# A change to a kernel

A Trainium2 kernel in raw Bass. Each change is traced through the code before it is run; then its result is given, and at the end why.

## The inputs

From the reference program:

~~~python
D_MODEL = 1024
BATCH = 1
SEQ = 1024
DEPTH = 1
CHUNK = 64
EPS = 1e-6
MLA_HEADS = 8
Q_RANK = 256
KV_RANK = 128
QK_NOPE = 64
QK_ROPE = 32
V_HEAD = 64
MLA_WIDTH = MLA_HEADS * V_HEAD
ROPE_THETA = 10000.0
Q_BLOCK = 128
SGU_GROUPS = 8
SGU_GROUP_DIM = 64
SGU_WIDTH = SGU_GROUPS * SGU_GROUP_DIM
SGU_LEN = 128
N_BRANCH = 2
N_GROUPS = 4
EXPERTS_PER_GROUP = 8
N_EXPERTS = N_GROUPS * EXPERTS_PER_GROUP
TOP_K = 2
D_EXPERT = 256
MOE_BLOCK = 128
SPLIT_POINTS = [Q_RANK, Q_RANK + KV_RANK, Q_RANK + KV_RANK + QK_ROPE,
                Q_RANK + KV_RANK + QK_ROPE + 2 * SGU_WIDTH]
IN_COLS = Q_RANK + KV_RANK + QK_ROPE + 2 * SGU_WIDTH + N_BRANCH * D_MODEL
kernel_name = "hybrid_mla_gmlp_hiermoe_block"
~~~

The reference program's inputs, by name, type and shape:

~~~text
x: float32 [1, 1024, 1024]
positions: int32 [1, 1024]
g_attn_norm: float32 [1, 1024]
w_in: float32 [1, 1024, 3488]
g_cq: float32 [1, 256]
w_uq: float32 [1, 256, 768]
g_ckv: float32 [1, 128]
w_uk: float32 [1, 128, 512]
w_uv: float32 [1, 128, 512]
w_o_attn: float32 [1, 512, 1024]
sgu_gain: float32 [1, 512]
sgu_bias: float32 [1, 512]
w_spatial: float32 [1, 8, 128, 128]
b_spatial: float32 [1, 8, 128]
w_o_sgu: float32 [1, 512, 1024]
w_out: float32 [1, 1024, 1024]
g_ffn_norm: float32 [1, 1024]
w_router_group: float32 [1, 1024, 4]
b_router_group: float32 [1, 4]
w_router_expert: float32 [1, 4, 1024, 8]
b_router_expert: float32 [1, 4, 8]
w_exp_gate: float32 [1, 32, 1024, 256]
w_exp_up: float32 [1, 32, 1024, 256]
w_exp_down: float32 [1, 32, 256, 1024]
g_final: float32 [1024]
~~~

## The kernel

This version passes the check below. Parts that the changes do not touch are left out, as marked.

~~~python
from contextlib import ExitStack
import numpy as np
import concourse.bass as bass
from concourse import mybir
F32 = mybir.dt.float32
F32R = mybir.dt.float32r
BF16 = mybir.dt.bfloat16
I32 = mybir.dt.int32
U32 = mybir.dt.uint32
ALU = mybir.AluOpType
ACT = mybir.ActivationFunctionType
AX = mybir.AxisListType.X
P = 128
D = 1024
T = 1024
NT = T // P
KD = D // P
HALF = 512
EPS = 1e-6
HEADS, NOPE, ROPE, VH = 8, 64, 32, 64
# ... lines 21 to 24 left out
KS = SGU // P
CHUNK = 64
G, EPG = 4, 8
NE = G * EPG
# ... lines 29 to 34 stand in the diff
FAR = 8192.0
NONE = 2.0 * T
# ... lines 37 to 39 left out
C2 = float(np.float32(np.floor((TWO_PI - C1) * 2 ** 21) / 2 ** 21))
C3 = float(TWO_PI - C1 - C2)
# ... lines 42 to 63 left out
def build(nc, a, out, stop_after=None):
    base = 16512
    with ExitStack() as ctx:
        def at(name, kb, shape, dt):
            return nc.alloc_sbuf_tensor_at(name, shape, dt, offset=base + int(kb * KB))
        sems = {}
        def sem(name):
            if name not in sems:
                sems[name] = ctx.enter_context(nc.semaphore(name))
            return sems[name]
        ident = at("ident", 0, [P, P], F32)
        iota_row = at("iota_row", 0.5, [P, P], F32)
# ... lines 76 to 78 left out
        before = at("before", 2.25, [P, P], BF16)
        ones_b = at("ones_b", 2.5, [P, P], BF16)
        iota_col = at("iota_col", 2.75, [P, 1], F32)
# ... lines 82 to 89 left out
        lsum = at("lsum", 3.75, [P, NQ], F32)
        rl = at("rl", 4, [P, NQ], F32)
# ... lines 92 to 99 stand in the diff
        n_last = at("n_last", 5.6875, [1, 8], I32)
        raw = [at(f"raw{i}", 8 + 4 * i, [P, KD, P], F32) for i in range(3)]
        w_hi = [at(f"w_hi{i}", 20 + 8 * i, [P, KD, P], F32R) for i in range(3)]
        w_lo = [at(f"w_lo{i}", 24 + 8 * i, [P, KD, P], F32R) for i in range(3)]
        ht_hi = at("ht_hi", 44, [P, KD, T], F32R)
        ht_lo = at("ht_lo", 76, [P, KD, T], F32R)
        xin = [at(f"xin{i}", 108 + 4 * i, [P, D], F32) for i in range(4)]
# ... lines 107 to 154 left out
        wo_hi = at("wo_hi", 44, [P, KD, D], F32R)
        wo_lo = at("wo_lo", 76, [P, KD, D], F32R)
        mt_hi = [at(f"mt_hi{i}", 108 + 8 * i, [P, KD, P], F32R) for i in range(2)]
        mt_lo = [at(f"mt_lo{i}", 112 + 8 * i, [P, KD, P], F32R) for i in range(2)]
        xre = [at(f"xre{i}", 124 + 4 * i, [P, D], F32) for i in range(2)]
        x2 = at("x2", 132, [P, NT, D], F32)
# ... lines 161 to 187 stand in the diff
            r_at[0] += -(-n // 32) * 32 / KB
# ... lines 189 to 224 stand in the diff
        acc = [at(f"acc{i}", 80 + 4 * i, [P, D], F32) for i in range(2)]
        res = [at(f"res{i}", 88 + 4 * i, [P, D], F32) for i in range(NT)]
        junk3 = at("junk3", 120, [P, D], F32)
        ps = ctx.enter_context(nc.psum_tensor("ps", [P, 8, HALF], F32))
        h2_dram = nc.dram_tensor("h2_dram", [T, D], F32, kind="Internal").ap()
        y_dram = nc.dram_tensor("y_dram", [2 * T, D], F32, kind="Internal").ap()
# ... lines 231 to 276 left out
        def load_units(sp, lo, hi):
            for n in range(lo, hi):
                if n >= 3:
                    sp.wait_ge(sem("w_split"), n - 2)
                for dst, src in unit_loads(n):
                    sp.dma_start(dst, src).then_inc(sem(f"raw_full{n % 3}"), 16)
# ... lines 283 to 299 left out
        def piece(g, it, j, last=False):
# ... lines 301 to 310 left out
            eng.wait_ge(sem("blocks_ready"), 1)
# ... lines 312 to 328 left out
        def _(sp):
# ... lines 330 to 359 left out
            if "U" in on:
# ... lines 361 to 363 left out
                sp.dma_start(ln_g[:, :], a["sgu_gain"].to_broadcast([P, SGU])).then_inc(sem("ln_full"), 16)
                sp.wait_ge(sem("q_lo_ready"), 2 * HEADS)
                sp.dma_start(ln_b[:, :], a["sgu_bias"].to_broadcast([P, SGU])).then_inc(sem("ln_full"), 16)
                load_units(sp, NZ + 3, NZ + NU)
            if "M" in on:
# ... lines 369 to 372 left out
                for hh in range(2):
                    sp.dma_start(sp_b[64 * hh:64 * hh + 64, :, :],
                                 bs[:, hh].to_broadcast([64, KS, P])).then_inc(sem("spb_full"), 16)
                load_units(sp, NZ + NU + 1, NZ + NU + NM)
            if "W" in on:
# ... lines 378 to 390 left out
                sp.dma_start(b_rt[:, 0:G], a["b_router_group"].to_broadcast([P, G])).then_inc(rt, 16)
                sp.dma_start(b_rt[:, EPG:NR], a["b_router_expert"].rearrange("a g e -> a (g e)").to_broadcast([P, NE])).then_inc(rt, 16)
                sp.dma_start(g_col[:, :], a["g_ffn_norm"].rearrange("a (k p) -> p (a k)", p=P)).then_inc(rt, 16)
                sp.wait_ge(sem("mix_ready"), 2 * KD)
                sp.dma_start(g_ffn[:, :], a["g_ffn_norm"].to_broadcast([P, D])).then_inc(sem("gf_full"), 16)
                def load(g, it, j, last=False):
                    c, n = piece(g, it, j, last)
                    if isinstance(it, int):
                        src = j
                    else:
                        src = sp.value_load(blk_e[0:1, bass.ds(it * 4 + j, 1)], min_val=0, max_val=NE - 1)
                    wait(sp, "w_lo_ready", n - 5)
                    w_d = (wg_d, wu_d, wd_d)[g]
                    sp.dma_start(raw_e[c % 6][:, :], w_d[bass.ds(src, 1)].rearrange("e p n -> (e p) n")).then_inc(
                        sem(f"raw_e_full{c % 6}"), 16)
                for t in range(NT):
# ... lines 407 to 412 left out
                    if t == 3:
                        sp.wait_ge(sem("wo_split"), KD)
# ... lines 415 to 431 stand in the diff
                    if left(1):
                        load(2, it, j + 1, not left(2))
                    if left(3):
                        load(0, it, j + 3)
# ... lines 436 to 438 left out
            if "C" in on:
                sp.dma_start(g_fin[:, :], a["g_final"].rearrange("(a d) -> a d", a=1).to_broadcast([P, D])).then_inc(sem("g_full"), 16)
# ... lines 441 to 451 left out
        def _(pe):
# ... lines 453 to 499 left out
            if "A" in on:
# ... lines 501 to 523 left out
                def scores(s):
# ... lines 525 to 531 left out
                    for c in range(i // 4 + 1):
                        m = min(n - c * HALF, HALF)
                        dst = ps[:, 2 * (s % 2) + c, :]
# ... lines 535 to 562 left out
                def values(s):
# ... lines 564 to 569 left out
                    dst = ps[0:VH, 6, (i % 4) * P:(i % 4 + 1) * P]
# ... lines 571 to 684 left out
            if "W" in on:
                def transposes(t, ks):
                    pe.wait_ge(sem("x2_ready"), t + 1 + (ks[0] > 0))
                    pe.wait_ge(sem("h2t_ready"), t)
                    for k in ks:
                        mm = pe.transpose(ps[:, 4 + k // 4, (k % 4) * P:(k % 4) * P + P],
                                          x2[:, t, k * P:(k + 1) * P], ident[:, :])
                    mm.then_inc(sem("x2_tr"), 1)
                def router(t, ks):
                    pe.wait_ge(sem("h2t_ready"), t + 1 + (ks[0] > 0))
                    if ks[0] == 0:
                        pe.wait_ge(sem("wrt_ready"), 1)
                        if t >= 1:
                            pe.wait_ge(sem("logit_ready"), t)
                    for k in ks:
                        mm = pe.matmul(ps[:, 6, 0:NR], h2t[:, k, :], w_rt[:, k, :], start=(k == 0), stop=(k == KD - 1))
                    if ks[-1] == KD - 1:
                        mm.then_inc(sem("rt_done"), 1)
                def ranks(t):
                    pe.wait_ge(sem("oe_ready"), t + 1)
# ... lines 705 to 718 stand in the diff
                whole, front, back = range(KD), range(KD // 2), range(KD // 2, KD)
                for t in range(NT):
                    pe.wait_ge(sem("mt_lo_ready"), t + 1)
                    if t >= 2:
                        pe.wait_ge(sem("x2_ready"), t - 1)
                    for n in range(2 * KD):
                        k, c = divmod(n, 2) if t < LAST else (n % KD, n // KD)
                        if t == 0:
                            pe.wait_ge(sem("wo_split"), k + 1)
                        cs = slice(c * HALF, (c + 1) * HALF)
                        mm = mm3(pe, ps[:, 2 * (t % 2) + c, :], (mt_hi[t % 2][:, k, :], mt_lo[t % 2][:, k, :]),
                                 (wo_hi[:, k, cs], wo_lo[:, k, cs]), k == 0, k == KD - 1)
                        if t == LAST and n == KD - 1:
                            mm.then_inc(sem("out_done"), 1)
                        if n == 1 and t >= 2:
# ... lines 734 to 740 stand in the diff
                        if t == LAST:
                            if n == 10:
                                transposes(LAST, front)
# ... lines 744 to 752 stand in the diff
                ranks(LAST)
# ... lines 754 to 765 stand in the diff
                    wait(pe, "xst_ready", it * 4 + j)
                    v = xs[j % 4][:, :].rearrange("s (p k) -> s k p", k=KD)
                    for k in range(KD):
                        mm = pe.transpose(ps[:, k // 4, (k % 4) * P:(k % 4) * P + P], v[:, k, :], ident[:, :])
# ... lines 770 to 797 left out
                def expert(it, j, left):
# ... lines 799 to 801 left out
                    if left(1):
                        columns(1, it, j + 1)
# ... lines 804 to 811 stand in the diff
                columns(1, 0, 0)
                rows_in(0, 2)
                experts(pe, expert)
        @block.scalar
        def _(act):
# ... lines 817 to 822 left out
            for t in range(NT):
# ... lines 824 to 828 left out
                act.activation(std[:, t:t + 1], ssq[:, t:t + 1], ACT.Sqrt, scale=1.0 / D, bias=epst[:, :]).then_inc(sem("std_ready"), 1)
# ... lines 830 to 915 left out
            if "U" in on:
                act.wait_ge(sem("ot_lo_ready"), KS)
                for jj in range(2 * NU):
                    f, c = divmod(jj, 2)
                    act.wait_ge(sem("uv_done"), jj + 1)
                    dst = (v_t if f < KS else u_t)[:, f % KS, c * HALF:(c + 1) * HALF]
# ... lines 922 to 927 left out
            if "M" in on:
# ... lines 929 to 935 left out
                for f in range(KD):
                    for kind in range(2):
                        act.wait_ge(sem("unit_done"), 3 * f + kind + 1)
                        for c in range(2):
# ... lines 940 to 942 left out
                            dst = mix[:, f, cs] if kind == 0 else sig_b[c][:, :]
# ... lines 944 to 966 left out
                        act.wait_ge(sem("rt_done"), t)
# ... lines 968 to 976 left out
                        act.wait_ge(sem("out_done"), t + 1)
# ... lines 978 to 983 left out
                act.wait_ge(sem("rt_done"), t)
# ... lines 985 to 1022 left out
                act.wait_ge(sem("out_done"), NT + 1)
# ... lines 1024 to 1027 left out
                act.wait_ge(sem("ediff_ready"), 1)
# ... lines 1029 to 1047 left out
        def _(dve):
            steps = [0]
            def link(ins):
                steps[0] += 1
                ins.then_inc(sem("dve_step"), 1)
                dve.wait_ge(sem("dve_step"), steps[0])
# ... lines 1054 to 1202 left out
            if "U" in on:
# ... lines 1204 to 1208 left out
                for t in range(NT):
# ... lines 1210 to 1220 left out
                    dve.scalar_tensor_tensor(normed, normed, rstd[:, NT + t:NT + t + 1], ln_b[:, :], ALU.mult, ALU.add).then_inc(sem("ln_ready"), 1)
                vn_low(NT - 1)
            if "M" in on:
# ... lines 1224 to 1226 left out
                dve.tensor_tensor(sp_lo[:, :, :], ps[:, 6:8, :].rearrange("p b (g c) -> p (b g) c", c=P),
                                  sp_hi[:, :, :].bitcast(F32), ALU.subtract).then_inc(sem("sp_lo_ready"), 1)
                dve.wait_ge(sem("spb_full"), 32)
                def gate_u(t):
# ... lines 1231 to 1234 left out
                    for hh in range(2):
                        r = slice(64 * hh, 64 * hh + 64)
                        dve.tensor_tensor(s_f[r, :, :], src[r, :, hh, :], sp_b[r, :, :], ALU.add).then_inc(sem("s_read"), 1)
                    dve.wait_ge(sem("s_read"), 2 * t + 2)
                    dve.tensor_tensor(s_f, s_f, u_t[:, :, t * P:(t + 1) * P], ALU.mult).then_inc(sem("s_ready"), 1)
                def gate_low(t):
                    dve.wait_ge(sem("s_hi_ready"), t + 1)
                    dve.tensor_tensor(st_lo[:, t, :, :], st_f[:, t, :, :], st_hi[:, t, :, :].bitcast(F32),
                                      ALU.subtract).then_inc(sem("s_lo_ready"), 1)
# ... lines 1244 to 1247 left out
                def wo_low(k):
                    dve.wait_ge(sem("wo_hi_ready"), k + 1)
                    dve.tensor_tensor(wo_lo[:, k, :], raw[k % 3][:, :, :].rearrange("p a b -> p (a b)"),
                                      wo_hi[:, k, :].bitcast(F32), ALU.subtract).then_inc(sem("wo_split"), 1)
                for f in range(KD):
# ... lines 1253 to 1255 left out
                    for c in range(2):
# ... lines 1257 to 1263 left out
                        dve.tensor_tensor(mix[:, f, cs], ps[:, 4 + c, :], mix[:, f, cs], ALU.mult).then_inc(sem("mix_a_ready"), 1)
# ... lines 1265 to 1267 left out
                        dve.tensor_tensor(mix[:, f, cs], mix[:, f, cs], sig_b[c][:, :], ALU.add).then_inc(sem("mix_ready"), 1)
            if "W" in on:
                def mt_low(t):
                    dve.wait_ge(sem("mt_hi_ready"), t + 1)
                    dve.tensor_tensor(mt_lo[t % 2][:, :, :], mix[:, :, t * P:(t + 1) * P], mt_hi[t % 2][:, :, :].bitcast(F32),
                                      ALU.subtract).then_inc(sem("mt_lo_ready"), 1)
# ... lines 1274 to 1277 left out
                        mt_low(1)
                link(dve.memset(w_rt[:, :, G:EPG], 0.0))
# ... lines 1280 to 1288 stand in the diff
                def rows_out(t, c0, c1):
                    n = c1 - c0
                    dve.tensor_tensor(x2[:, t, c0 * HALF:c1 * HALF], ps[:, 2 * (t % 2) + c0:2 * (t % 2) + c1, :].rearrange("p b c -> p (b c)"),
                                      xre[t % 2][:, c0 * HALF:c1 * HALF], ALU.add).then_inc(sem("x2_ready"), 1)
                def normed(t):
# ... lines 1294 to 1297 left out
                    dve.scalar_tensor_tensor(h2[t % 2][:, :], x2[:, t, :], rstd[:, 8 + t:9 + t], g_ffn[:, :],
                                             ALU.mult, ALU.mult).then_inc(sem("h2_ready"), 1)
                def route(t):
                    dve.wait_ge(sem("rt_done"), t + 1)
                    dve.scalar_tensor_tensor(logit[:, t, :], ps[:, 6, 0:NR], rstd[:, 8 + t:9 + t], b_rt[:, :],
                                             ALU.mult, ALU.add).then_inc(sem("logit_ready"), 1)
                    dve.wait_ge(sem("logit_ready"), t + 1)
                    link(dve.max(g8[:, t, :], logit[:, t, 0:EPG]))
                    link(dve.max_index(gi[:, :], g8[:, t, :], logit[:, t, 0:EPG]))
                    link(dve.tensor_tensor(gne[:, :], iota_row[:, 0:G], gi[:, 0:1].to_broadcast([P, G]), ALU.not_equal))
                    link(dve.scalar_tensor_tensor(lmask[:, :].rearrange("p (g e) -> p g e", g=G),
                                                  gne[:, :].unsqueeze(2).to_broadcast([P, G, EPG]), -BIG,
# ... lines 1310 to 1344 stand in the diff
                dve.wait_ge(sem(f"xre_full{t % 2}"), 16 * (t // 2 + 1))
                rows_out(t, 0, 1)
                place(t - 1)
                dve.wait_ge(sem("half_sq_ready"), 1)
                dve.tensor_scalar(half_eps[:, :], half_sq[:, :], 1.0 / D, EPS, ALU.mult, ALU.add).then_inc(sem("half_eps_ready"), 1)
                dve.wait_ge(sem("out_done"), NT + 1)
                rows_out(t, 1, 2)
                normed(t)
                route(t)
# ... lines 1354 to 1361 stand in the diff
                    dve.wait_ge(sem("gexp_ready"), 1)
                    link(dve.tensor_reduce(ptop[:, :], ex[:, :, :], AX, ALU.add))
                    link(dve.reciprocal(ptop[:, :], ptop[:, :]))
                    dve.wait_ge(sem("gexp_ready"), 2)
                    link(dve.tensor_scalar(gatew[:, 0, :], gatew[:, 1, :], 1.0, None, ALU.add))
                    link(dve.reciprocal(gatew[:, 0, :], gatew[:, 0, :]))
# ... lines 1368 to 1413 stand in the diff
                    dve.wait_ge(sem("w_hi_ready"), n + 1)
                    dve.tensor_tensor(we_lo[c % 4][:, :], raw_e[c % 6][:, :], we_hi[c % 4][:, :].bitcast(F32), ALU.subtract).then_inc(sem("w_lo_ready"), 1)
                def rows_low(it, j):
                    dve.wait_ge(sem("xst_hi_ready"), it * 4 + (j + 1))
                    dve.tensor_tensor(xst_lo[j % 2][:, :, :], ps[:, 0:2, :].rearrange("p b (k c) -> p (b k) c", c=P),
                                      xst_hi[j % 2][:, :, :].bitcast(F32), ALU.subtract).then_inc(sem("xst_ready"), 1)
                def hidden(it, j):
                    dve.wait_ge(sem("sg_ready"), it * 4 + (j + 1))
                    wait(dve, "hid_tr", it * 4 + j)
                    dve.tensor_tensor(hid[:, :], ps[:, 2 + j % 2, DE:2 * DE], sg[:, :], ALU.mult).then_inc(sem("hid_ready"), 1)
                def hidden_low(it, j):
                    dve.wait_ge(sem("hidt_hi_ready"), it * 4 + (j + 1))
                    dve.tensor_tensor(hidt_lo[:, :, :].rearrange("p a b -> p (a b)"), ps[:, 4, 0:2 * P],
                                      hidt_hi[:, :, :].rearrange("p a b -> p (a b)").bitcast(F32), ALU.subtract).then_inc(sem("hidt_ready"), 1)
                def expert(it, j, left):
# ... lines 1429 to 1432 left out
                        hidden(it, j + 1)
                        low(2, it, j + 1, not left(2))
# ... lines 1435 to 1444 stand in the diff
                rows_low(0, 0)
                low(0, 0, 1)
# ... lines 1447 to 1454 left out
            if "C" in on:
                dve.wait_ge(sem("g_full"), 32)
                def combine(t):
# ... lines 1458 to 1462 left out
                    dve.scalar_tensor_tensor(acc[t % 2][:, :], yin[t][:, 1, :], gatew[:, 1, t:t + 1], acc[t % 2][:, :],
                                             ALU.mult, ALU.add).then_inc(sem("acc_ready"), 1)
                combine(0)
                for t in range(NT):
# ... lines 1467 to 1470 left out
                    dve.scalar_tensor_tensor(res[t][:, :], acc[t % 2][:, :], rstd[:, 16 + t:17 + t], g_fin[:, :],
                                             ALU.mult, ALU.mult).then_inc(sem("res_ready"), 1)
        @block.gpsimd
        def _(pool):
# ... lines 1475 to 1480 left out
            if "A" in on:
                def head_split(h):
# ... lines 1483 to 1486 left out
                    pool.tensor_tensor(h_lo[h % 2][:, :], h_raw[:, :], h_hi[h % 2][:, :].bitcast(F32),
                                       ALU.subtract).then_inc(sem("hw_split"), 1)
                def value_split(h):
# ... lines 1490 to 1492 left out
                    pool.tensor_tensor(v_lo[h % 2][:, :, :], head_values(h), v_hi[h % 2][:, :, :].bitcast(F32),
                                       ALU.subtract).then_inc(sem("v_split"), 1)
# ... lines 1495 to 1497 left out
                pool.tensor_tensor(wv_lo[:, :], wv_raw[:, :], wv_hi[:, :].bitcast(F32), ALU.subtract).then_inc(sem("wv_split"), 1)
                head_split(0)
                for h in range(HEADS):
                    for j in range(2):
                        pool.wait_ge(sem("q_hi_ready"), 2 * h + j + 1)
                        pool.tensor_tensor(q_lo[h % 2][:, j * HALF:(j + 1) * HALF], q_tmp[:, :],
                                           q_hi[h % 2][:, j * HALF:(j + 1) * HALF].bitcast(F32), ALU.subtract).then_inc(sem("q_lo_ready"), 1)
# ... lines 1505 to 1518 left out
            if "E" in on:
                x_copies, y_copies = pool.alloc_register("x_copies"), pool.alloc_register("y_copies")
                pool.reg_mov(x_copies, 0)
# ... lines 1522 to 1541 stand in the diff
                    pool.indirect_dma_start(y_dram, bass.IndirectOffsetOnAxis(ycol[j % 2][:, :], 0), y[j % 2][:, :], None,
# ... lines 1543 to 1563 stand in the diff
        "w_router_expert", "b_router_expert", "w_exp_gate", "w_exp_up", "w_exp_down", "g_final"]
def kernel(**inputs):
# ... lines 1566 to 1582 left out
~~~

## The check

Each version is built for the chip and then run in the instruction-level simulator with its race detector on. The run must end, and the outputs must be finite and agree with the reference within bounds. A version can fail by a data race, a semaphore race, a deadlock, NaN or inf, wrong values, a read of memory that it has not written, or a refusal by the build. The simulator fills memory that was never written with NaN and refuses most reads of bytes that still belong to an earlier tile.

## Change 1, to the kernel above

~~~diff
--- before.py
+++ after.py
@@ -29,6 +29,8 @@
 DE = 256
 NOVF = 15
 NBLK = 48
+LV = 8
+EMPTY = LV * NE
 NR = EPG + NE
 C_UV, C_GATE = QR + KVR + ROPE, QR + KVR + ROPE + 2 * SGU
 BIG = 1.0e30
@@ -92,8 +94,6 @@
         bnst = at("bnst", 4.25, [P, NT, 6], F32)
         bnag = at("bnag", 4.5, [P, NT, 2], F32)
         gatew = at("gatew", 4.75, [P, 2, NT], F32)
-        yidx = at("yidx", 5, [P, NBLK], U32)
-        xidx = at("xidx", 5.25, [P, NBLK], U32)
         xcol = [at(f"xcol{i}", 5.75 + i / 32, [P, 1], U32) for i in range(4)]
         ycol = [at(f"ycol{i}", 5.875 + i / 32, [P, 1], U32) for i in range(2)]
         blk_e = at("blk_e", 5.5, [1, NBLK], I32)
@@ -161,27 +161,37 @@
         h2 = [at(f"h2{i}", 164 + 4 * i, [P, D], F32) for i in range(2)]
         h2t = at("h2t", 40, [P, KD, P], F32)
         g_ffn = at("g_ffn", 36, [P, D], F32)
-        val = at("val", 2, [P, NT, 2, 2], F32)
+        val = at("val", 2, [P, NT, 2], F32)
+        steps_of_p = at("steps_of_p", 2.0625, [P, 8], F32)
         g8 = at("g8", 3.5, [P, NT, 8], F32)
         m8 = at("m8", 3.75, [P, NT, 8], F32)
-        rk = at("rk", 4, [P, 2, NT], F32)
         half_sq = at("half_sq", 4.125, [P, 1], F32)
         half_eps = at("half_eps", 4.15625, [P, 1], F32)
-        oe = at("oe", 6, [P, 2, NT, NE], F32)
+        blk_c = at("blk_c", 4.25, [1, NBLK], I32)
+        of_blk = at("of_blk", 5, [P, 2, NE], F32)
+        xidx = at("xidx", 6, [P, EMPTY + 1], U32)
+        yidx = at("yidx", 204, [P, EMPTY + 1], U32)
         w_rt = at("w_rt", 32, [P, KD, NR], F32)
         b_rt = at("b_rt", 33.25, [P, NR], F32)
         logit = at("logit", 33.5, [P, NT, NR], F32)
         g_col = at("g_col", 34.75, [P, KD], F32)
+        rk = at("rk", 34.8125, [P, 2], F32)
+        ob = at("ob", 34.84375, [P, 2], F32)
+        rr = at("rr", 34.875, [P, 2], F32)
         cum_b = at("cum_b", 35, [P, NT, NE], BF16)
         oe_b = [at(f"oe_b{i}", 35.5 + i / 16, [P, NE], BF16) for i in range(2)]
         gi = at("gi", 35.625, [P, 8], U32)
         ei = at("ei", 35.65625, [P, 8], U32)
         gne = at("gne", 35.6875, [P, G], F32)
-        lmask = at("lmask", 35.75, [P, NE], F32)
-        prod = at("prod", 204, [P, 2, NE], F32)
-        sel_b = [at(f"sel_b{i}", 204.25 + i / 2, [P, 2, 2, NE], F32R) for i in range(2)]
-        sel_a = [at(f"sel_a{i}", 205.25 + i, [P, 2, P], F32R) for i in range(2)]
-        r_at = [176.0]
+        above = at("above", 35.71875, [P, 2, 7], F32)
+        lmask = at("lmask", 35.78125, [P, NE], F32)
+        level = at("level", 35.90625, [P, 2, LV], F32)
+        prod = at("prod", 1.5, [P, 2, NE], F32)
+        oe = at("oe", 1.75, [P, 2, NE], F32)
+        oev = at("oev", 5.25, [P, 2, NE], F32)
+        sel_b = at("sel_b", 204, [P, 2, LV, NE], F32R)
+        sel_a = at("sel_a", 206, [P, 2, P], F32R)
+        r_at = [205.0625]
         def scratch(name, shape, dt=F32):
             n = int(np.prod(shape[1:])) * 4
             t = at(name, r_at[0], shape, dt)
@@ -189,36 +199,29 @@
             return t
         ex = scratch("ex", [P, NT, G])
         ptop = scratch("ptop", [P, NT])
-        over = at("over", 204, [P, NE, 7], F32)
+        over = scratch("over", [P, NE, 7])
         novf = scratch("novf", [P, NE])
         incl = scratch("incl", [P, NE])
         ostart = scratch("ostart", [P, NE])
-        steps_of_p = scratch("steps_of_p", [P, 8])
-        ovf = scratch("ovf", [1, 16])
+        not_in = scratch("not_in", [P, NE])
+        bprod = scratch("bprod", [P, 2, NE])
+        bsum = scratch("bsum", [P, 2])
         fours = scratch("fours", [1, 4])
         more = scratch("more", [1, 4])
         groups = scratch("groups", [1, 1])
-        osk = scratch("osk", [P, NT])
-        ob = scratch("ob", [P, NT])
-        none = scratch("none", [P, NT])
-        oblk = scratch("oblk", [P, NT])
-        orow = scratch("orow", [P, NT])
-        ovc = at("ovc", r_at[0], [1, 16, NE], F32)
-        oprod = scratch("oprod", [P, NT, NE])
-        is_blk = scratch("is_blk", [P, NT, 16])
-        osel_b = scratch("osel_b", [P, NT, 2, 16], F32R)
-        osel_a = at("osel_a", 172, [P, NT, P], F32R)
-        assert r_at[0] <= 180, r_at
-        raw_e = [at(f"raw_e{i}", 8 + 8 * i, [P, 2048], F32) for i in range(6)]
+        assert r_at[0] <= 207.875, r_at
+        tabf = at("tabf", 32, [P, EMPTY], F32)
+        past = at("past", 33, [P, EMPTY], F32)
+        raw_e = [at(f"raw_e{i}", (8, 16, 24, 172, 180, 188)[i], [P, 2048], F32) for i in range(6)]
         we_hi = [at(f"we_hi{i}", 56 + 16 * i, [P, 2048], F32R) for i in range(4)]
         we_lo = [at(f"we_lo{i}", 64 + 16 * i, [P, 2048], F32R) for i in range(4)]
-        xs = [at(f"xs{i}", (184, 188, 192, 196)[i], [P, D], F32) for i in range(4)]
-        xst_hi = [at(f"xst_hi{i}", (120, 180)[i], [P, KD, P], F32R) for i in range(2)]
-        xst_lo = [at(f"xst_lo{i}", (124, 128)[i], [P, KD, P], F32R) for i in range(2)]
-        sg = at("sg", 200, [P, DE], F32)
-        hid = at("hid", 201, [P, DE], F32)
-        hidt_hi = at("hidt_hi", 202, [P, 2, P], F32R)
-        hidt_lo = at("hidt_lo", 203, [P, 2, P], F32R)
+        xs = [at(f"xs{i}", (196, 200, 52, 40)[i], [P, D], F32) for i in range(4)]
+        xst_hi = [at(f"xst_hi{i}", (120, 44)[i], [P, KD, P], F32R) for i in range(2)]
+        xst_lo = [at(f"xst_lo{i}", (124, 48)[i], [P, KD, P], F32R) for i in range(2)]
+        sg = at("sg", 36, [P, DE], F32)
+        hid = at("hid", 37, [P, DE], F32)
+        hidt_hi = at("hidt_hi", 38, [P, 2, P], F32R)
+        hidt_lo = at("hidt_lo", 39, [P, 2, P], F32R)
         y = [at(f"y{i}", 164 + 4 * i, [P, D], F32) for i in range(2)]
         yin = [at(f"yin{i}", 8 + 8 * i, [P, 2, D], F32) for i in range(NT)]
         g_fin = at("g_fin", 72, [P, D], F32)
@@ -415,17 +418,14 @@
                         load(0, 0, 0)
                         load(1, 0, 0)
                         load(0, 0, 1)
+                    if t == NT - 2:
+                        sp.wait_ge(sem("mt_lo_ready"), NT)
+                        load(1, 0, 1)
+                        load(2, 0, 0)
+                        load(0, 0, 2)
                 sp.wait_ge(sem("h2_ready"), NT)
                 sp.dma_start(h2_dram[(NT - 1) * P:NT * P, :], h2[(NT - 1) % 2][:, :]).then_inc(sem(f"h2_stored{(NT - 1) % 2}"), 16)
             if "E" in on:
-                sp.wait_ge(sem("out_done"), NT + 1)
-                sp.wait_ge(sem("rt_done"), NT)
-                load(2, 0, 0)
-                load(0, 0, 2)
-                sp.wait_ge(sem("xs_full0"), 16)
-                sp.wait_ge(sem("ediff_ready"), 1)
-                sp.wait_ge(sem("totals_done"), 1)
-                load(1, 0, 1)
                 def expert(it, j, left):
                     if left(2):
                         load(1, it, j + 2)
@@ -705,14 +705,15 @@
                     if t:
                         pe.wait_ge(sem("sel_ready"), t)
                         pe.wait_ge(sem("cum_ready"), t)
-                    mm = pe.matmul(ps[:, 6, 128:128 + NE], before[:, :], oe_b[t % 2][:, :], start=True, stop=t == 0)
+                    dst = ps[:, 6 if t < NT - 2 else 0, 128:128 + NE]
+                    mm = pe.matmul(dst, before[:, :], oe_b[t % 2][:, :], start=True, stop=t == 0)
                     if t:
-                        mm = pe.matmul(ps[:, 6, 128:128 + NE], ones_b[:, :], cum_b[:, t, :], start=False, stop=True)
+                        mm = pe.matmul(dst, ones_b[:, :], cum_b[:, t, :], start=False, stop=True)
                     mm.then_inc(sem("rank_done"), 1)
                 def table(t):
                     pe.wait_ge(sem("sel_ready"), t + 1)
                     for k in range(2):
-                        mm = pe.matmul(ps[:, 7, 0:2 * NE], sel_a[t % 2][:, k, :], sel_b[t % 2][:, k, :, :].rearrange("p a e -> p (a e)"),
+                        mm = pe.matmul(ps[:, 7, 0:EMPTY], sel_a[:, k, :], sel_b[:, k, :, :].rearrange("p l e -> p (l e)"),
                                        start=t + k == 0, stop=t == NT - 1 and k == 1)
                     mm.then_inc(sem("sel_used"), 1)
                 LAST = NT - 1
@@ -734,7 +735,7 @@
                             ranks(t - 2)
                         if n == 3 and t >= 1:
                             transposes(t - 1, whole)
-                        if n == 5 and t >= 2:
+                        if n == 9 and t >= 2:
                             table(t - 2)
                         if n == 7 and t >= 1:
                             router(t - 1, whole)
@@ -744,9 +745,9 @@
                             if n == 12:
                                 ranks(LAST - 1)
                             if n == 14:
-                                table(LAST - 1)
                                 router(LAST, front)
                     mm.then_inc(sem("out_done"), 1)
+                table(LAST - 1)
                 transposes(LAST, back)
                 router(LAST, back)
             if "R" in on:
@@ -754,12 +755,10 @@
                 table(LAST)
                 pe.matmul(ps[:, 6, 64:64 + NE], ones_b[:, :], cum_b[:, LAST, :], start=True, stop=False)
                 pe.matmul(ps[:, 6, 64:64 + NE], ones_b[:, :], oe_b[LAST % 2][:, :], start=False, stop=True).then_inc(sem("totals_done"), 1)
-                def overflow_table(k):
-                    pe.wait_ge(sem("osel_ready"), k + 1)
-                    for t in range(NT):
-                        mm = pe.matmul(ps[:, 7, 64:96], osel_a[:, t, :], osel_b[:, t, :, :].rearrange("p a b -> p (a b)"),
-                                       start=t + k == 0, stop=t == NT - 1 and k == 1)
-                    mm.then_inc(sem("osel_used"), 1)
+                pe.wait_ge(sem("blocks_summed"), 1)
+                for i in range(2):
+                    mm = pe.transpose(ps[0:1, 6, 128 + i * P:128 + (i + 1) * P], bsum[:, i:i + 1], ident[:, :])
+                mm.then_inc(sem("blocks_turned"), 1)
             if "E" in on:
                 def rows_in(it, j):
                     pe.wait_ge(sem(f"xs_full{j % 4}"), (it + (j // 4 + 1)) * 16)
@@ -804,8 +803,6 @@
                     down(it, j, not left(1))
                     if left(3):
                         rows_in(it, j + 3)
-                    if isinstance(it, int) and j in (1, 2):
-                        overflow_table(j - 1)
                 rows_in(0, 0)
                 columns(0, 0, 0)
                 rows_in(0, 1)
@@ -1280,9 +1277,16 @@
                 link(dve.memset(b_rt[:, G:EPG], -BIG))
                 link(dve.memset(cum_b[:, 0, :], 0.0))
                 for k in range(2):
-                    for i in range(2):
-                        link(dve.tensor_scalar(val[:, :, k, i], iota_row[:, 0:NT], float(P), float(i * k * T) - NONE, ALU.mult, ALU.add))
-                link(dve.tensor_scalar(val[:, :, :, :], val[:, :, :, :], iota_col[:, :], None, ALU.add))
+                    link(dve.tensor_scalar(val[:, :, k], iota_row[:, 0:NT], float(P), float(k * T) - NONE, ALU.mult, ALU.add))
+                link(dve.tensor_scalar(val[:, :, :], val[:, :, :], iota_col[:, :], None, ALU.add))
+                link(dve.tensor_scalar(steps_of_p[:, 0:7], iota_row[:, 1:8], float(P), None, ALU.mult))
+                link(dve.tensor_copy(of_blk[:, 0, :], iota_row[:, 0:NE]))
+                link(dve.tensor_scalar(of_blk[:, 1, :], iota_row[:, 0:NE], float(NE - EMPTY), None, ALU.add))
+                link(dve.tensor_scalar(oev[:, 0, 0:1], iota_col[:, :], float(NE), None, ALU.mult))
+                link(dve.tensor_scalar(of_blk[:, 1, :], of_blk[:, 1, :], oev[:, 0, 0:1], None, ALU.add))
+                for b in (blk_e, blk_c):
+                    link(dve.tensor_copy(b[0:1, 0:NE], iota_row[0:1, 0:NE]))
+                link(dve.memset(xidx[:, EMPTY:EMPTY + 1], int(NONE)))
                 dve.wait_ge(sem("rt_full"), 128)
                 dve.tensor_tensor(w_rt[:, :, :], w_rt[:, :, :], g_col[:, :].unsqueeze(2).to_broadcast([P, KD, NR]),
                                   ALU.mult).then_inc(sem("wrt_ready"), 1)
@@ -1310,35 +1314,43 @@
                                                   logit[:, t, EPG:NR].rearrange("p (g e) -> p g e", g=G), ALU.mult, ALU.add))
                     link(dve.max(m8[:, t, :], lmask[:, :]))
                     link(dve.max_index(ei[:, :], m8[:, t, :], lmask[:, :]))
-                    link(dve.tensor_tensor(oe[:, :, t, :], iota_row[:, 0:NE].unsqueeze(1).to_broadcast([P, 2, NE]),
+                    link(dve.tensor_tensor(oe[:, :, :], iota_row[:, 0:NE].unsqueeze(1).to_broadcast([P, 2, NE]),
                                            ei[:, 0:2].unsqueeze(2).to_broadcast([P, 2, NE]), ALU.is_equal))
                     if t >= 2:
                         dve.wait_ge(sem("rank_done"), t - 1)
-                    dve.tensor_tensor(oe_b[t % 2][:, :], oe[:, 0, t, :], oe[:, 1, t, :], ALU.add).then_inc(sem("oe_ready"), 1)
+                    dve.tensor_tensor(oe_b[t % 2][:, :], oe[:, 0, :], oe[:, 1, :], ALU.add).then_inc(sem("oe_ready"), 1)
                     if t + 1 < NT:
                         dve.wait_ge(sem("oe_ready"), t + 1)
                         dve.tensor_tensor(cum_b[:, t + 1, :], cum_b[:, t, :], oe_b[t % 2][:, :], ALU.add).then_inc(sem("cum_ready"), 1)
                         dve.wait_ge(sem("cum_ready"), t + 1)
-                    if t >= 2:
-                        dve.wait_ge(sem("sel_used"), t - 1)
-                    link(dve.tensor_tensor(sel_b[t % 2][:, :, :, :], oe[:, :, t, :].unsqueeze(2).to_broadcast([P, 2, 2, NE]),
-                                           val[:, t, :, :].unsqueeze(3).to_broadcast([P, 2, 2, NE]), ALU.mult))
+                    link(dve.tensor_tensor(oev[:, :, :], oe[:, :, :], val[:, t, :].unsqueeze(2).to_broadcast([P, 2, NE]), ALU.mult))
                 def place(t):
                     dve.wait_ge(sem("rank_done"), t + 1)
-                    link(dve.tensor_tensor(prod[:, :, :], oe[:, :, t, :], ps[:, 6, 128:128 + NE].unsqueeze(1).to_broadcast([P, 2, NE]), ALU.mult))
-                    link(dve.tensor_reduce(rk[:, :, t], prod[:, :, :], AX, ALU.add))
-                    dve.tensor_tensor(sel_a[t % 2][:, :, :], iota_row[:, :].unsqueeze(1).to_broadcast([P, 2, P]),
-                                      rk[:, :, t].unsqueeze(2).to_broadcast([P, 2, P]), ALU.is_equal).then_inc(sem("sel_ready"), 1)
+                    counts = ps[:, 6 if t < NT - 2 else 0, 128:128 + NE]
+                    link(dve.tensor_tensor(prod[:, :, :], oe[:, :, :], counts.unsqueeze(1).to_broadcast([P, 2, NE]), ALU.mult))
+                    link(dve.tensor_reduce(rk[:, :], prod[:, :, :], AX, ALU.add))
+                    link(dve.tensor_tensor(above[:, :, :], rk[:, :].unsqueeze(2).to_broadcast([P, 2, 7]),
+                                           steps_of_p[:, 0:7].unsqueeze(1).to_broadcast([P, 2, 7]), ALU.is_ge))
+                    link(dve.tensor_reduce(ob[:, :], above[:, :, :], AX, ALU.add))
+                    link(dve.scalar_tensor_tensor(rr[:, :], ob[:, :], -float(P), rk[:, :], ALU.mult, ALU.add))
+                    link(dve.tensor_tensor(level[:, :, :], iota_row[:, 0:LV].unsqueeze(1).to_broadcast([P, 2, LV]),
+                                           ob[:, :].unsqueeze(2).to_broadcast([P, 2, LV]), ALU.is_equal))
+                    if t:
+                        dve.wait_ge(sem("sel_used"), t)
+                    link(dve.tensor_tensor(sel_b[:, :, :, :], level[:, :, :].unsqueeze(3).to_broadcast([P, 2, LV, NE]),
+                                           oev[:, :, :].unsqueeze(2).to_broadcast([P, 2, LV, NE]), ALU.mult))
+                    dve.tensor_tensor(sel_a[:, :, :], iota_row[:, :].unsqueeze(1).to_broadcast([P, 2, P]),
+                                      rr[:, :].unsqueeze(2).to_broadcast([P, 2, P]), ALU.is_equal).then_inc(sem("sel_ready"), 1)
                 dve.wait_ge(sem("gf_full"), 16)
                 for t in range(NT - 1):
                     dve.wait_ge(sem("out_done"), t + 1)
                     dve.wait_ge(sem(f"xre_full{t % 2}"), 16 * (t // 2 + 1))
                     rows_out(t, 0, 2)
+                    if t:
+                        place(t - 1)
                     normed(t)
                     if t + 2 < NT:
                         mt_low(t + 2)
-                    if t:
-                        place(t - 1)
                     route(t)
                 t = NT - 1
                 dve.wait_ge(sem("out_done"), NT)
@@ -1354,8 +1366,14 @@
                 place(t)
             if "R" in on:
                 dve.wait_ge(sem("sel_used"), NT)
-                dve.tensor_scalar(xidx[:, 0:NE], ps[:, 7, 0:NE], NONE, None, ALU.add).then_inc(sem("tab_read"), 1)
-                dve.tensor_scalar(yidx[:, 0:NE], ps[:, 7, NE:2 * NE], NONE, None, ALU.add).then_inc(sem("tab_read"), 1)
+                def table_part(c):
+                    link(dve.tensor_scalar(tabf[:, c], ps[:, 7, c], NONE, None, ALU.add))
+                    link(dve.tensor_scalar(past[:, c], tabf[:, c], float(T), -float(T), ALU.is_ge, ALU.mult))
+                    return dve.tensor_tensor(xidx[:, c], tabf[:, c], past[:, c], ALU.add)
+                primary = slice(0, NE)
+                link(dve.tensor_scalar(tabf[:, primary], ps[:, 7, primary], NONE, None, ALU.add))
+                link(dve.tensor_scalar(past[:, primary], tabf[:, primary], float(T), -float(T), ALU.is_ge, ALU.mult))
+                dve.tensor_tensor(xidx[:, primary], tabf[:, primary], past[:, primary], ALU.add).then_inc(sem("tab_read"), 1)
                 dve.tensor_tensor(ex[:, :, :], logit[:, :, 0:G], g8[:, :, 0:1].to_broadcast([P, NT, G]), ALU.subtract).then_inc(sem("gmax_ready"), 1)
                 dve.tensor_tensor(gatew[:, 1, :], m8[:, :, 1], m8[:, :, 0], ALU.subtract).then_inc(sem("ediff_ready"), 1)
                 def gates():
@@ -1368,46 +1386,31 @@
                     link(dve.tensor_tensor(gatew[:, 0, :], gatew[:, 0, :], ptop[:, :], ALU.mult))
                     link(dve.tensor_tensor(gatew[:, 1, :], gatew[:, 1, :], gatew[:, 0, :], ALU.mult))
                 def overflow_blocks():
-                    link(dve.tensor_scalar(steps_of_p[:, 0:7], iota_row[:, 1:8], float(P), None, ALU.mult))
+                    c = slice(NE, EMPTY)
+                    link(dve.tensor_scalar(tabf[:, c], ps[:, 7, c], NONE, None, ALU.add))
+                    link(dve.tensor_scalar(past[:, c], tabf[:, c], float(T), -float(T), ALU.is_ge, ALU.mult))
+                    link(dve.tensor_tensor(xidx[:, c], tabf[:, c], past[:, c], ALU.add))
+                    link(dve.tensor_copy(yidx[:, 0:EMPTY], tabf[:, :]))
+                    dve.memset(yidx[:, EMPTY:EMPTY + 1], int(NONE)).then_inc(sem("tab_read"), 1)
                     dve.wait_ge(sem("totals_done"), 1)
                     link(dve.tensor_tensor(over[:, :, :], ps[:, 6, 64:64 + NE].unsqueeze(2).to_broadcast([P, NE, 7]),
                                            steps_of_p[:, 0:7].unsqueeze(1).to_broadcast([P, NE, 7]), ALU.is_gt))
                     link(dve.tensor_reduce(novf[:, :], over[:, :, :], AX, ALU.add))
                     link(dve.tensor_tensor_scan(incl[:, :], ones[:, 0:NE], novf[:, :], 0.0, ALU.mult, ALU.add))
                     link(dve.tensor_tensor(ostart[:, :], incl[:, :], novf[:, :], ALU.subtract))
+                    link(dve.tensor_scalar(not_in[:, :], ostart[:, :], iota_col[:, :], None, ALU.is_le))
+                    link(dve.scalar_tensor_tensor(not_in[:, :], incl[:, :], iota_col[:, :], not_in[:, :], ALU.is_le, ALU.subtract))
+                    link(dve.scalar_tensor_tensor(of_blk[:, 1, :], ostart[:, :], -float(NE), of_blk[:, 1, :], ALU.mult, ALU.add))
+                    link(dve.tensor_tensor(bprod[:, :, :], of_blk[:, :, :], not_in[:, :].unsqueeze(1).to_broadcast([P, 2, NE]), ALU.mult))
+                    dve.tensor_reduce(bsum[:, :], bprod[:, :, :], AX, ALU.add).then_inc(sem("blocks_summed"), 1)
                     link(dve.tensor_scalar(fours[0:1, :], iota_row[0:1, 0:4], 4.0, None, ALU.mult))
                     link(dve.tensor_tensor(more[0:1, :], fours[0:1, :], incl[0:1, NE - 1:NE].to_broadcast([1, 4]), ALU.is_lt))
                     link(dve.tensor_reduce(groups[0:1, :], more[0:1, :], AX, ALU.add))
-                    link(dve.tensor_scalar(groups[0:1, :], groups[0:1, :], float(NE // 4 - 1), None, ALU.add))
-                    link(dve.tensor_copy(n_last[0:1, 0:1], groups[0:1, :]))
-                    link(dve.tensor_copy(blk_e[0:1, 0:NE], iota_row[0:1, 0:NE]))
-                    link(dve.tensor_tensor(ovc[0:1, :, :], incl[0:1, :].unsqueeze(1).to_broadcast([1, 16, NE]),
-                                           iota_row[0:1, 0:16].unsqueeze(2).to_broadcast([1, 16, NE]), ALU.is_le))
-                    link(dve.tensor_reduce(ovf[0:1, :], ovc[0:1, :, :], AX, ALU.add))
-                    link(dve.tensor_scalar(ovf[0:1, :], ovf[0:1, :], float(NE - 1), None, ALU.min))
-                    dve.tensor_copy(blk_e[0:1, NE:NBLK], ovf[0:1, :]).then_inc(sem("blocks_ready"), 1)
-                def overflow_rows(k):
-                    if k:
-                        dve.wait_ge(sem("osel_used"), k)
-                    link(dve.tensor_tensor(over[:, 0:NT, :], rk[:, k, :].unsqueeze(2).to_broadcast([P, NT, 7]),
-                                           steps_of_p[:, 0:7].unsqueeze(1).to_broadcast([P, NT, 7]), ALU.is_ge))
-                    link(dve.tensor_reduce(ob[:, :], over[:, 0:NT, :], AX, ALU.add))
-                    link(dve.tensor_tensor(oprod[:, :, :], oe[:, k, :, :], ostart[:, :].unsqueeze(1).to_broadcast([P, NT, NE]), ALU.mult))
-                    link(dve.tensor_reduce(osk[:, :], oprod[:, :, :], AX, ALU.add))
-                    link(dve.tensor_scalar(none[:, :], ob[:, :], 0.0, FAR, ALU.is_equal, ALU.mult))
-                    link(dve.scalar_tensor_tensor(oblk[:, :], ob[:, :], -1.0, osk[:, :], ALU.add, ALU.add))
-                    link(dve.tensor_tensor(oblk[:, :], oblk[:, :], none[:, :], ALU.add))
-                    link(dve.scalar_tensor_tensor(orow[:, :], ob[:, :], -float(P), rk[:, k, :], ALU.mult, ALU.add))
-                    link(dve.tensor_tensor(is_blk[:, :, :], iota_row[:, 0:16].unsqueeze(1).to_broadcast([P, NT, 16]),
-                                           oblk[:, :].unsqueeze(2).to_broadcast([P, NT, 16]), ALU.is_equal))
-                    link(dve.tensor_tensor(osel_b[:, :, :, :], is_blk[:, :, :].unsqueeze(2).to_broadcast([P, NT, 2, 16]),
-                                           val[:, :, k, :].unsqueeze(3).to_broadcast([P, NT, 2, 16]), ALU.mult))
-                    dve.tensor_tensor(osel_a[:, :, :], iota_row[:, :].unsqueeze(1).to_broadcast([P, NT, P]),
-                                      orow[:, :].unsqueeze(2).to_broadcast([P, NT, P]), ALU.is_equal).then_inc(sem("osel_ready"), 1)
-                def overflow_table():
-                    dve.wait_ge(sem("osel_used"), 2)
-                    dve.tensor_scalar(xidx[:, NE:NBLK], ps[:, 7, 64:80], NONE, None, ALU.add).then_inc(sem("tab_read"), 1)
-                    dve.tensor_scalar(yidx[:, NE:NBLK], ps[:, 7, 80:96], NONE, None, ALU.add).then_inc(sem("tab_read"), 1)
+                    link(dve.tensor_scalar(n_last[0:1, 0:1], groups[0:1, :], float(NE // 4 - 1), None, ALU.add))
+                    dve.wait_ge(sem("blocks_turned"), 1)
+                    link(dve.tensor_scalar(blk_e[0:1, NE:NBLK], ps[0:1, 6, 128:128 + 16], -1.0, None, ALU.mult))
+                    dve.tensor_scalar(blk_c[0:1, NE:NBLK], ps[0:1, 6, 256:256 + 16], -1.0, float(EMPTY), ALU.mult,
+                                      ALU.add).then_inc(sem("blocks_ready"), 1)
             if "E" in on:
                 def low(g, it, j, last=False):
                     c, n = piece(g, it, j, last)
@@ -1435,10 +1438,6 @@
                     if left(3):
                         low(0, it, j + 3)
                         rows_low(it, j + 3)
-                    if isinstance(it, int) and j < 2:
-                        overflow_rows(j)
-                    if isinstance(it, int) and j == 2:
-                        overflow_table()
                 low(0, 0, 0)
                 low(1, 0, 0)
                 overflow_blocks()
@@ -1522,20 +1521,23 @@
                 pool.reg_mov(y_copies, 0)
                 last_token, last_row = pool.to_reg(T - 1), pool.to_reg(2 * T - 1)
                 def column(it, j):
-                    return slice(j, j + 1) if isinstance(it, int) else bass.ds(it * 4 + j, 1)
+                    if isinstance(it, int):
+                        return slice(j, j + 1)
+                    return bass.ds(pool.value_load(blk_c[0:1, bass.ds(it * 4 + j, 1)], min_val=0, max_val=EMPTY), 1)
                 def rows_at(it, j, column):
                     pool.indirect_dma_start(xs[j % 4][:, :], None, h2_dram, bass.IndirectOffsetOnAxis(column, 0),
                                             bounds_check=last_token, oob_is_err=False).then_inc(sem(f"xs_full{j % 4}"), 16)
-                def gather(it, j):
-                    pool.tensor_copy(xcol[j % 4][:, :], xidx[:, column(it, j)]).then_inc(sem("xcol_ready"), 1)
+                def gather(it, j, c):
+                    pool.tensor_copy(xcol[j % 4][:, :], xidx[:, c]).then_inc(sem("xcol_ready"), 1)
                     pool.reg_add(x_copies, x_copies, 1)
                     pool.wait_ge(sem("tab_read"), 1)
                     pool.wait_ge(sem("xcol_ready"), x_copies)
                     rows_at(it, j, xcol[j % 4][:, :])
                 def scatter(it, j):
+                    c = column(it, j)
                     pool.wait_ge(sem("y_ready"), it * 4 + (j + 1))
                     wait(pool, f"y_sent{j % 2}", it * 32 + 8 * (j - j % 2))
-                    pool.tensor_copy(ycol[j % 2][:, :], yidx[:, column(it, j)]).then_inc(sem("ycol_ready"), 1)
+                    pool.tensor_copy(ycol[j % 2][:, :], yidx[:, c]).then_inc(sem("ycol_ready"), 1)
                     pool.reg_add(y_copies, y_copies, 1)
                     pool.wait_ge(sem("tab_read"), 2)
                     pool.wait_ge(sem("ycol_ready"), y_copies)
@@ -1543,21 +1545,26 @@
                                             bounds_check=last_row, oob_is_err=False).then_inc(sem(f"y_sent{j % 2}"), 16)
                 def expert(it, j, left):
                     if left(4):
+                        c = column(it, j + 4)
                         pool.wait_ge(sem("xs_tr"), it * 4 + (j + 1))
-                        gather(it, j + 4)
-                    if isinstance(it, int) and j == 3:
-                        pool.wait_ge(sem("tab_read"), 4)
+                        gather(it, j + 4, c)
                     scatter(it, j)
+                def clear(j):
+                    pool.memset(xs[j][:, :], 0.0).then_inc(sem("xs_clear"), 1)
+                    pool.wait_ge(sem("xs_clear"), j + 1)
                 pool.wait_ge(sem("mt_lo_ready"), NT)
-                for j in range(4):
-                    pool.memset(xs[j][:, :], 0.0).then_inc(sem("xs_clear"), 1)
-                pool.wait_ge(sem("xs_clear"), 4)
+                clear(0)
+                clear(1)
                 for i in range(2):
                     pool.wait_ge(sem(f"h2_stored{i}"), 16 * NT // 2)
                 pool.wait_ge(sem("tab_read"), 1)
                 for j in range(4):
+                    if j == 2:
+                        pool.wait_ge(sem("out_done"), NT + 1)
+                        pool.wait_ge(sem("rt_done"), NT)
+                    if j >= 2:
+                        clear(j)
                     rows_at(0, j, xidx[:, j:j + 1])
-                pool.wait_ge(sem("tab_read"), 2)
                 experts(pool, expert)
 _INS = ["x", "positions", "g_attn_norm", "w_in", "g_cq", "w_uq", "g_ckv", "w_uk", "w_uv", "w_o_attn", "sgu_gain",
         "sgu_bias", "w_spatial", "b_spatial", "w_o_sgu", "w_out", "g_ffn_norm", "w_router_group", "b_router_group",
~~~

### Trace

1. Hunks in order.
- Constants: LV=8, EMPTY=256.
- The old yidx and xidx at 5 and 5.25 go.
- Map: val, steps_of_p, blk_c, of_blk, xidx (257 columns at 6), yidx (204), rk/ob/rr/above/level, prod 1.5, oe 1.75, oev 5.25, single sel_b 204 and sel_a 206, scratch from 205.0625, tabf/past 32/33. raw_e 3..5 move to 172/180/188, xs to 196/200/52/40, xst 1 to 44/48, sg..hidt_lo to 36..39.
- SP: three loads move to t=6 behind `mt_lo_ready`.
- PE: ranks 6 and 7 go to bank 0, table is 256 columns of bank 7 at n=9, overflow_table goes, two transposes of bsum are added.
- DVE: set-up, route, place and overflow_blocks are rewritten; overflow_rows goes.
- Pool: columns come from blk_c, xs is cleared in two parts, the `tab_read` waits change.

2. Top of memory. Scratch bytes: ex 128, ptop 32, over 896, novf/incl/ostart/not_in 512, bprod 256, bsum/fours/more/groups 128; total 1952. It ends at 205.0625+1.90625=206.96875, under the asserted 207.875. yidx takes 1028 bytes and ends at 205.004, below scratch. Both overlie sel_b (204..206) and sel_a (206..207), which PE reads. The first writer, ex, follows `dve.wait_ge(sem("sel_used"), NT)`; count 8 comes from table(7). Closed.

3. Small tiles. of_blk ends at 5.25, oev at 5.5 where blk_e begins. above ends at 35.773, level at 35.969, before g_ffn at 36. blk_c covers exactly bnst's 192 bytes, and bnst's name belongs to the earlier norm. prod and oe cover 1.5..2.0. The lines at 76 to 78 that say what lived there, and where `ones` for the scan sits, are left out; this stays open.

4. tabf/past over w_rt and logit. The primary slice writes 32..32.125 and 33..33.125, inside w_rt, whose last read is router(7); route(7) waited `rt_done`. The wide slice writes past up to 34, over logit from 33.5. Is logit still needed? Its last read is `dve.tensor_tensor(ex...)`, earlier on the same queue (the Trainium skill's TensorE page calls the Vector queue strict FIFO), with linked waits after it. Closed.

5. Early loads. Steady order per j is (1,j+2), (2,j+1), (0,j+3); at j=-1 that is (1,1), (2,0), (0,2), the new order, hence slots 3, 4, 5 if piece counts that way (its body is left out). They land in 172..196. h2 ends at 172. The bytes above must be mix or free: the wait is `mt_lo_ready` 8, whose last subtraction reads mix, the same guard that Pool uses for xs. Does SP hang at t=6? mt_low(7) runs in DVE's iteration 5, after normed(5); it needs out_done and mt_hi, and no tile-7 xre. No cycle in the printed lines.

6. xs 2 and 3. 52..56 is wo_hi, 40..44 is h2t. Pool clears them after `out_done` 9 and `rt_done` 8, the last reads of both. xst_hi1/xst_lo1 in wo_hi follow PE work of stage E. sg/hid/hidt replace g_ffn, last read by normed(7), before place(7), `sel_ready` 8 and PE's table(7). Closed.

7. Single buffers. DVE iteration t runs rows_out(t), place(t-1), normed, mt_low, route(t). So oe and oev of t-1 are used before route(t) overwrites them; at the end place(6), route(7), place(7). place(t) waits `sel_used` t before sel_b and sel_a. Trips: place(1) needs table(0), at PE iteration 2, n=9, which needs place(0) from DVE iteration 1, which needs ranks(0) at PE iteration 2, n=1. place(6) needs table(5), PE iteration 7 n=9, before ranks(6) at n=12. place(7) needs table(6), after the out_done 9 increment; that waits sel_ready 7 from place(6), which DVE runs before waiting out_done 9. No cycle.

8. Banks. ranks(6) writes bank 0 with out tile 7 in banks 2 and 3; bank 0 held tile 6, read by rows_out(6) before route(6) gives oe_ready 7. ranks(7) waits sel_ready 7, so place(6) has read. place(7)'s read precedes sel_ready 8, table(7) and the first rows_in. For t below 6, place(t-1) reads bank 6 while router(t) may come: is there a bank conflict? No semaphore orders them. The read is the first DVE step after rows_out(t), once ranks(t-1) is done; router(t) must still wait for eight transposes and the ACT copy to h2t. The read now sits earlier than before, so the gap grows. This closes only by timing.

9. Table accumulation. Bank 7, 256 fp32 columns, start only at t=k=0; transposes use 4 and 5, router and ranks 6 or 0, so nothing clears bank 7's bits. Values are val, in -2048..-1, short integers; empty cells give 0+2048. Rank at most 1023 gives level at most 7. xidx: k=1 gives 1024+tok, minus 1024 is tok; empty gives 1024, above last_token 1023, skipped. yidx: empty 2048 is above 2047, skipped.

10. Block map. not_in becomes (incl<=p)-(ostart<=p), -1 only for the owner. of_blk 1 is e-224+32p-32·ostart, which is column-256. Negated sums give e, and bsum·(-1)+256 gives the column. Example: p=3, ostart=2, e=5: 5-224+96-64=-187; column 69=2·32+5, level 2, right for the second overflow block. With no owner: column 256, expert 0; xidx column 256 is memset to 2048. Index 256 is inside 257 columns.

11. PE turn. The transposes write [1,128] at bank 6 columns 128..384 from bsum [128,1]; the totals at 64..96 were read before `blocks_summed`. DVE reads partition 0 after `blocks_turned`. Stage E on PE needs rows_low(0,0), which DVE issues after overflow_blocks, so bank 6 stays quiet. Does the wait on blocks_summed deadlock? DVE first needs w_hi_ready 2; ACT's order in E is left out, but DVE's own low(0), low(1), rows_low order suggests ACT splits both first. totals_done precedes the PE wait.

12. scatter copies yidx before `wait_ge(tab_read, 2)`, and the earlier wait on 2 is gone. Is the first read ordered? y_ready 1 needs PE's stage E, which follows blocks_summed, which follows DVE's linked `tensor_copy(yidx...)`. Closed through PE. Column 256 is read only in dynamic trips, after scatter's wait on 2. The removed wait on 4 covered overflow columns; xidx is written there before `blocks_ready`, awaited at `eng.wait_ge(sem("blocks_ready"), 1)`. blk_c is the instruction that carries that increment.

13. Weighing. No fault follows from the printed lines. The riskiest new access is Pool's copy of yidx ahead of its own wait, closed by `pe.wait_ge(sem("blocks_summed"), 1)`. Left open: old owners of 1.5..2.0, ACT's order, Pool registers for the added value_loads, and the timing-only gap in bank 6. The forecast is a pass; if it fails, wrong values through a clobbered constant or a race come first.

Verdict before the run: it passes the check (chance of passing: 73 in 100).

### Result

The version failed with a data race.

~~~text
PsumBankConflict: PSUM bank conflict (core 0): PE WRITE(ps) and the earlier DVE READ(ps) both use PSUM bank 6, partitions 0-31, and nothing orders them: the earlier instruction is DVE instruction #487 and engine PE is only synchronized with DVE instructions through #486.
Prior Instruction I-9433 : DVE TensorTensor wait:S[rank_done]>=1 out=[dt.float32@prod_199_set:[[64, 128], [1, 64]]] in=[dt.float32@oe_200_set:[[64, 128], [1, 64]], dt.float32@ps_set+3200:[[4096, 128], [0, 2], [1, 32]]] op=AluOpType.mult  update:S[dve_step]++1
Current Instruction I-5522 :  PE Matmult wait:S[logit_ready]>=1 out=[dt.float32@ps_set+3072:[[4096, 128], [1, 40]]] in=[dt.float32@w_rt_183_set:[[320, 128], [1, 40]], dt.float32@h2t_171_set:[[1024, 128], [1, 128]]] start_tensor_calc=True stop_tensor_calc=False tile_size=(128, 128) tile_position=(0, 0) 
~~~

## Trying a fix

Step 8 found it: DVE #487, waiting `rank_done` 1, is place(0)'s read of bank 6; I-5522 is router(1). `logit_ready` 1 precedes that read. Moving `table(t - 2)` from n 5 to 9 put its `sel_ready` wait behind router, which must now wait itself.

~~~diff
--- before.py
+++ after.py
@@ -697,4 +697,5 @@
                         if t >= 1:
                             pe.wait_ge(sem("logit_ready"), t)
+                            pe.wait_ge(sem("sel_ready"), min(t, NT - 2))
                     for k in ks:
                         mm = pe.matmul(ps[:, 6, 0:NR], h2t[:, k, :], w_rt[:, k, :], start=(k == 0), stop=(k == KD - 1))
~~~

`sel_ready` t follows place(t-1)'s linked read, so router(t) cannot overlap it. ranks(t-1) and table(t-2), which place(t-1) needs, both precede router(t) on PE, so no cycle arises. Count 6 suffices for router(7), because place(6) reads bank 0. No memory or count changes. The left-out ACT order and earlier owners of the moved buffers could still hide a second fault. Chance of passing: 80 in 100.

The patched version passed the check.

The pass confirms that the added `sel_ready` wait removes the reported conflict and that the changed program completes correctly in the simulator; the patched version was not run on a chip. It cures the fault. Router may no longer overlap the rest of `place(t - 1)` after its read. For `router(7)` the wait adds nothing, as `table(5)` already waited for 6. Restoring `n == 5` would also mend it, but undo that line.

## Why change 1 failed

The deciding rule, from the message and the Trainium skill's PSUM page, is that different columns of one bank and quadrant still collide. Before the change, `table(t - 2)` ran at n=5, and its `pe.wait_ge(sem("sel_ready"), t + 1)` held the router back until the read was over. A chip errs only if the accesses coincide. In the changed version no wait keeps them apart; whether they coincide there was not tried.

The trace in hindsight. Step 8 reached the exact place and wrote "No semaphore orders them", then closed it with "This closes only by timing". It assumed that a likely gap counts as order; the check runs a race detector, which asks for an order that waits supply. It also said the gap grows, without asking what had protected the pair. Step 1 recorded the table at n=9 but no later step compared it with the router at n=7.

Step 8's "For t below 6" is also short by one: `place(5)` reads bank 6 too, so `router(6)` is exposed, and the patched version's wait covers it. Step 7's absence of a cycle holds, but it proved progress, not order between the router's write and the read. Step 13 listed the gap as open and still forecast a pass.

To carry over. When a call containing a semaphore wait moves later on its engine, list the instructions it used to precede and check each for memory shared with the work that the wait covered: the same bytes, or in PSUM the same bank and quadrant even at other columns. Where they conflict, find another wait that orders them or add one. An expected time gap between two engines on one bank and quadrant does not close that check.
